# A change to a kernel

A Trainium2 kernel in Tile. Each change is traced through the code before it is run; then its result is given, and at the end why.

## The inputs

From the reference program:

~~~python
D_MODEL = 2048
BATCH = 1
SEQ = 256
DEPTH = 1
SSM_WIDTH = D_MODEL // 2
SSM_GROUP = 16
SSM_GROUPS = SSM_WIDTH // SSM_GROUP
SSM_STATE = 64
DT_MIN = 0.001
DT_MAX = 0.1
ATTN_HEADS = 8
HEAD_DIM = 128
ATTN_WIDTH = ATTN_HEADS * HEAD_DIM
MOBA_BLOCK = 256
MOBA_TOPK = 3
Q_BLOCK = 128
REL_BUCKETS = 32
REL_MAX_DIST = 128
D_FF = 4 * D_MODEL
N_MOD = 6
EPS = 1e-6
NEG_INF = -1e30
IN_WIDTH = SSM_WIDTH + 3 * ATTN_WIDTH + 2 * D_MODEL
kernel_name = "hybrid_s5_moba_gated_block"
_drawn_inputs = setup_inputs
def setup_inputs(seed: int = 0) -> dict:
    key = jax.random.key(seed)
    ks = jax.random.split(key, 24)
    f32 = jnp.float32
    nrm = lambda k, shape, s: jax.random.normal(k, shape, f32) * s
    n_idx = jnp.arange(SSM_STATE, dtype=f32)
    a_re = -0.5 + nrm(ks[4], (DEPTH, SSM_GROUPS, SSM_STATE), 0.01)
    a_im = math.pi * n_idx + nrm(ks[5], (DEPTH, SSM_GROUPS, SSM_STATE), 0.01)
    log_dt = jax.random.uniform(ks[6], (DEPTH, SSM_GROUPS), f32,
                                math.log(DT_MIN), math.log(DT_MAX))
    return {
        "x": nrm(ks[0], (BATCH, SEQ, D_MODEL), 1.0),
        "c": nrm(ks[1], (BATCH, D_MODEL), 1.0),
        "rel_bias": nrm(ks[2], (REL_BUCKETS, ATTN_HEADS), 0.5),
        "w_ada": nrm(ks[3], (DEPTH, D_MODEL, N_MOD * D_MODEL), 0.5 * D_MODEL ** -0.5),
        "b_ada": nrm(ks[7], (DEPTH, N_MOD * D_MODEL), 0.02),
        "norm_mix_g": 1.0 + nrm(ks[8], (DEPTH, D_MODEL), 0.02),
        "w_in": nrm(ks[9], (DEPTH, D_MODEL, IN_WIDTH), D_MODEL ** -0.5),
        "ssm_a_re": a_re,
        "ssm_a_im": a_im,
        "ssm_log_dt": log_dt,
        "ssm_b_re": nrm(ks[10], (DEPTH, SSM_GROUPS, SSM_STATE, SSM_GROUP), (2 * SSM_GROUP) ** -0.5),
        "ssm_b_im": nrm(ks[11], (DEPTH, SSM_GROUPS, SSM_STATE, SSM_GROUP), (2 * SSM_GROUP) ** -0.5),
        "ssm_c_re": nrm(ks[12], (DEPTH, SSM_GROUPS, SSM_GROUP, SSM_STATE), (2 * SSM_STATE) ** -0.5),
        "ssm_c_im": nrm(ks[13], (DEPTH, SSM_GROUPS, SSM_GROUP, SSM_STATE), (2 * SSM_STATE) ** -0.5),
        "ssm_d": nrm(ks[14], (DEPTH, SSM_WIDTH), 1.0),
        "w_glu": nrm(ks[15], (DEPTH, SSM_WIDTH, SSM_WIDTH), SSM_WIDTH ** -0.5),
        "b_glu": nrm(ks[16], (DEPTH, SSM_WIDTH), 0.02),
        "w_proj_ssm": nrm(ks[17], (DEPTH, SSM_WIDTH, D_MODEL), SSM_WIDTH ** -0.5),
        "w_proj_attn": nrm(ks[18], (DEPTH, ATTN_WIDTH, D_MODEL), ATTN_WIDTH ** -0.5),
        "w_out": nrm(ks[19], (DEPTH, D_MODEL, D_MODEL), D_MODEL ** -0.5),
        "norm_mlp_g": 1.0 + nrm(ks[20], (DEPTH, D_MODEL), 0.02),
        "w_ff1": nrm(ks[21], (DEPTH, D_MODEL, D_FF), D_MODEL ** -0.5),
        "w_ff2": nrm(ks[22], (DEPTH, D_FF, D_MODEL), D_FF ** -0.5),
        "norm_final_g": 1.0 + nrm(ks[23], (D_MODEL,), 0.02),
    }
def setup_inputs(seed=0):
    import zlib
    import numpy as np
    out = dict(_drawn_inputs(seed))
    spreads = {}
    factors = {'rel_bias': 3.412,
     'norm_mix_g': 8.0,
     'ssm_a_re': 64.0,
     'ssm_a_im': 64.0,
     'ssm_log_dt': 64.0,
     'ssm_b_re': 64.0,
     'ssm_b_im': 64.0,
     'ssm_c_re': 64.0,
     'ssm_c_im': 64.0,
     'w_glu': 2.732,
     'b_glu': 64.0,
     'norm_mlp_g': 6.184,
     'norm_final_g': 8.323}
    for name, (base, spread) in spreads.items():
        noise = np.random.default_rng([zlib.crc32(name.encode()), seed]).standard_normal(out[name].shape)
        drawn = base * np.exp(spread * noise) if base else spread * noise
        out[name] = __import__('jax').numpy.asarray(drawn.astype(out[name].dtype))
    for name, factor in factors.items():
        out[name] = (out[name] * factor).astype(out[name].dtype)
    return out
~~~

## The kernel

This version passes the check below. Parts that the changes do not touch are left out, as marked.

~~~python
import math
from contextlib import ExitStack, nullcontext
import numpy as np
import concourse.bacc as bacc
import concourse.bass as bass
import concourse.tile as tile
from concourse import mybir
from concourse.bass_utils import run_bass_kernel_spmd as _run
from concourse.masks import make_identity
F32 = mybir.dt.float32
F32R = mybir.dt.float32r
I32 = mybir.dt.int32
AF = mybir.ActivationFunctionType
OP = mybir.AluOpType
AX = mybir.AxisListType
P = 128
S = 256
D = 2048
KT = D // P
DFF = 8192
H = 8
EPS = 1e-6
NEG = -1e30
MAGIC = 12582912.0
LOG2E = 1.4426950408889634
LN2H = 0.693145751953125
LN2L = math.log(2.0) - LN2H
INV2PI = 1.0 / (2.0 * math.pi)
PI1 = 6.28125
PI2 = float(np.float32(np.round((2 * math.pi - PI1) * 2.0 ** 20) / 2.0 ** 20))
PI3 = 2 * math.pi - PI1 - PI2
SIN2PI = 2.0 * math.pi * (1.0 - 2.0 ** -21)
GELU_A = math.sqrt(0.044715)
GELU_B = math.sqrt(2.0 / math.pi)
VL = 383
OFF = 300
HOT = 4000
OF1 = 3000
SR1 = .27
# ... lines 40 to 57 stand in the diff
TW = 3
TF = 3
def _bucket_onehot():
    d = np.arange(256)
    nf = np.maximum(d, 1).astype(np.float32)
    large = 16 + (np.log(nf / np.float32(16)) / np.float32(math.log(8.0)) * np.float32(16)).astype(np.int32)
    b = np.where(d < 16, d, np.minimum(large, 31))
    oh = np.zeros((32, VL), np.float32)
    oh[b, 255 - d] = 1.0
    return oh
class Kern:
    def __init__(self, ctx, tc, a, out):
        self.tc, self.nc, self.a, self.out = tc, tc.nc, a, out
        e = ctx.enter_context
        self.cp = e(tc.tile_pool(name="cp", bufs=1))
        self.big = e(tc.tile_pool(name="big", bufs=1))
        self.wp = e(tc.tile_pool(name="wp", bufs=3))
        self.ps = e(tc.tile_pool(name="ps", bufs=1, space=bass.MemoryType.PSUM))
        self.dr = e(tc.tile_pool(name="dr", bufs=1, space=bass.MemoryType.DRAM))
        self.lanes = {}
# ... lines 78 to 89 stand in the diff
        return self.bank(name) if self.early else self.aux(name)
    def slot(self, tag, shape, dt=F32, name=None):
        return self.big.tile(shape, dt, name=name or tag, tag=tag, bufs=1)
    def after(self, ins=None):
        return self.tc.issue_after(ins.ins) if ins else nullcontext()
    def pin(self, ins):
        return self.tc.keep_in_program_order(ins)
    def idle(self, n):
        o = self.aux("unread")[:, 0:S]
        for _ in range(n):
            with self.after(self.adac):
                self.nc.tensor.matmul(o, self.whi[:, 0:P], self.whi[:, 0:S], start=True, stop=True)
    def lane(self, name, jobs, rate, credit=0.0):
        self.lanes[name] = [list(jobs), rate, credit]
    def pace(self, name, rate):
        self.lanes[name][1] = rate
    def step(self):
        for ln in self.lanes.values():
            ln[2] = min(ln[2] + ln[1], 3.0)
            while ln[0] and ln[2] >= 1.0:
                ln[2] -= 1.0
                ln[0].pop(0)()
    def flush(self, *names):
        for n in names or list(self.lanes):
            while self.lanes[n][0]:
                self.lanes[n][0].pop(0)()
    def load(self, src, kt, c0):
        w = self.wp.tile([P, 1024], F32, name="wraw", tag="wraw", bufs=7)
        if isinstance(kt, list):
            rows = src[kt[0] * P:(kt[0] + 2) * P, c0:c0 + 512].rearrange("(k p) c -> p k c", p=P)
            self.last = self.nc.sync.dma_start(w.rearrange("p (k c) -> p k c", k=2), rows)
        else:
            self.last = self.nc.sync.dma_start(w, src[kt * P:(kt + 1) * P, c0:c0 + 1024])
        return w
    def split(self, hi, lo, src):
        with self.after(self.hgate):
            h = self.nc.scalar.copy(hi, src)
        with self.after(self.gate):
            s = self.nc.vector.tensor_sub(lo, src, hi.bitcast(F32))
        self.done.append((s, h))
        return s
    def stream(self, src, kts, c0, homes=()):
        homes = list(homes)
        for kt in kts:
            with self.tc.high_priority(offset=OFF):
                w = self.load(src, kt, c0)
                if homes:
                    hi, lo = homes.pop(0)
                else:
                    hi = self.wp.tile([P, 1024], F32R, name="whi", tag="whi", bufs=4)
                    lo = self.wp.tile([P, 1024], F32R, name="wlo", tag="wlo", bufs=4)
                self.gate, self.hgate = self.gates.pop(0) if self.gates else (None, None)
                self.split(hi, lo, w)
                self.gate = self.hgate = None
            if not isinstance(kt, list):
                self.want(kt)
            yield kt, hi, lo
# ... lines 147 to 153 stand in the diff
            if i in mid:
                mid[i]()
            for blk in range(8):
                o = banks[blk // 2][:, (blk % 2) * S:(blk % 2 + 1) * S]
                c = slice(blk * P, (blk + 1) * P)
                st, sp = i == 0 and blk % 2 == 0, i == n - 1
                nc.tensor.matmul(o, hi[:, c], xh[:, kx, :], start=st, stop=False, skip_group_check=True)
                nc.tensor.matmul(o, hi[:, c], xl[:, kx, :], start=False, stop=False, skip_group_check=True)
                self.mm = nc.tensor.matmul(o, lo[:, c], xh[:, kx, :], start=False, stop=sp, skip_group_check=True)
                if blk == 3:
                    self.mid = self.mm
            self.whi = hi
# ... lines 166 to 172 stand in the diff
            for blk in range(4):
                for k, kt in enumerate(ks):
                    c = slice(512 * k + blk * P, 512 * k + (blk + 1) * P)
                    nc.tensor.matmul(banks[blk], hi[:, c], x2[:, :, kt, :], start=i + k == 0, stop=False,
                                     skip_group_check=True)
                    self.mm = nc.tensor.matmul(banks[blk][:, S:2 * S], lo[:, c], x2[:, 0, kt, :], start=False,
                                               stop=i == n - 1 and k == 1, skip_group_check=True)
# ... lines 180 to 186 stand in the diff
            u = (i,) + unit
            held.append(u)
            for t in range(2):
                if t and n - tail <= i < n - 1:
                    continue
                tk = slice(t * P, (t + 1) * P)
                for s in range(2):
                    o = banks[t * 2 + s]
                    c = slice(s * 512, (s + 1) * 512)
                    for q, kt, hi, lo in held if t else [u]:
                        kx = kt - koff
                        with self.after(prev if tail > 1 and i == n - 1 and t + s else None):
                            nc.tensor.matmul(o, xh[:, kx, tk], hi[:, c], start=q == 0, stop=False)
                            nc.tensor.matmul(o, xl[:, kx, tk], hi[:, c], start=False, stop=False)
                            self.mm = last = nc.tensor.matmul(o, xh[:, kx, tk], lo[:, c], start=False, stop=q == n - 1)
                    prev = last
                if t:
                    held = []
        return banks
    def ada_first(self, j, kt, done, home=None, gate=None):
        nc = self.nc
        n = 4 * (1 - j) + kt
        st = {}
        def load(i):
            if home is None:
                w = st[i] = self.wp.tile([P, 1024], F32, name="wraw", tag="wraw", bufs=7)
            else:
                w = st[i] = home[i]
            with self.after(self.last):
                ld = nc.sync.dma_start(w, self.a["wan"][j, kt, i])
            if self.early or home is not None:
                self.last = ld
        def total(i):
            w = st.pop(i).rearrange("p (k n) -> p k n", k=8)
            if i == 0:
                st["p"] = self.aux("adap")
            p = st["p"][:, 0:P]
            with self.after(None if self.early else gate):
                for k in range(8):
                    q = 32 * (k % 4)
                    m = nc.tensor.matmul(p[q:q + 32, :], self.cz[:, 8 * i + k, :], w[:, k, :], start=i == 0 and k < 4,
                                     stop=i == 1 and k > 3, tile_position=(0, q), skip_group_check=True)
            if i == 1:
                acc = self.s4[:, 512 + P * n:640 + P * n]
                self.acopy = nc.scalar.copy(acc, p)
                st["acc"], st["last"] = acc, m
        def fold(gate=None):
            pc = self.tmp("adac")
            with self.after(gate):
                self.adac = nc.tensor.matmul(pc[:, 0:1], st["acc"], self.ones[:, 0:1], start=True, stop=True)
            done(pc[:, 0:1])
        return ([(lambda i=i: load(i), lambda i=i: total(i)) for i in range(2)], fold, lambda: st["last"])
    def ada_job(self, vec, k0, n, done, ring=None):
        nc, v = self.nc, self.nc.vector
        pc = self.cp.tile([P, 2 * n], F32, name="pc", tag=f"pc{n}", bufs=3)
        st = {}
        def load(i):
            w = st[i] = ring.pop(0) if ring else self.wp.tile([P, 1024], F32, name="wraw", tag="wraw", bufs=7)
# ... lines 245 to 263 left out
            w = st[i] = self.wp.tile([P, 1024], F32, name="wraw", tag="wraw", bufs=7)
# ... lines 265 to 319 left out
    def ada_bcast(self, cols, dst, gate=None):
        p = self.aux("adab")
# ... lines 322 to 325 left out
        self.nc.scalar.copy(dst, p)
# ... lines 327 to 357 left out
    def load_x(self):
        self.x = self.slot("X16", [P, 2, D], name="x")
# ... lines 360 to 363 left out
    def rstd(self, ss, n, name):
# ... lines 365 to 368 left out
        nc.vector.tensor_scalar(v, ss, 1.0 / D, EPS, op0=OP.mult, op1=OP.add)
# ... lines 370 to 373 left out
        self.rs_last = nc.vector.scalar_tensor_tensor(s, t, 1.5, s, op0=OP.add, op1=OP.mult)
        return s
    def norm1(self):
        nc, v = self.nc, self.nc.vector
        x = self.x
        p = self.aux("ss")
# ... lines 380 to 387 left out
        v.tensor_scalar(w, p[:, 0:S], 1.0 / D, EPS, op0=OP.mult, op1=OP.add)
# ... lines 389 to 392 left out
        v.scalar_tensor_tensor(s, u, 1.5, s, op0=OP.add, op1=OP.mult)
# ... lines 394 to 397 left out
    def make_h1(self, k0, A, B, n=2):
# ... lines 399 to 404 left out
        self.split(self.ah[:, k0:k0 + n, :], self.al[:, k0:k0 + n, :], h[:, 0:n, :])
    def bias_prep(self):
# ... lines 407 to 413 left out
        p = self.aux("bv")
# ... lines 415 to 428 left out
    def bias_load(self):
# ... lines 430 to 432 left out
        for g in range(4):
            src = bass.AP(tensor=s.tensor, offset=s.offset + (P - 1 - 32 * g) * H,
                          ap=[[3 * P * H - H, 32], [1, S * H]])
            self.nc.gpsimd.dma_start(tz[32 * g:32 * g + 32], src)
    def exp_acc(self, x, name):
# ... lines 438 to 442 left out
        v.tensor_scalar(nn, xc, LOG2E, MAGIC, op0=OP.mult, op1=OP.add)
        v.tensor_scalar(nn, nn, MAGIC, None, op0=OP.subtract)
        v.scalar_tensor_tensor(r, nn, -LN2H, xc, op0=OP.mult, op1=OP.add)
        v.scalar_tensor_tensor(r, nn, -LN2L, r, op0=OP.mult, op1=OP.add)
        v.tensor_scalar(q, r, 1.0 / 5040, None, op0=OP.mult)
        for k in (720, 120, 24, 6, 2, 1):
            v.scalar_tensor_tensor(q, q, 1.0 / k, r, op0=OP.add, op1=OP.mult)
        v.tensor_scalar(n1, nn, 0.5, MAGIC, op0=OP.mult, op1=OP.add)
        v.tensor_scalar(n1, n1, MAGIC, None, op0=OP.subtract)
        v.tensor_sub(nn, nn, n1)
        for s, k in ((s1, n1), (s2, nn)):
            v.tensor_scalar(s, k, 127.0, MAGIC, op0=OP.add, op1=OP.add)
# ... lines 455 to 457 left out
    def ssm_params(self):
# ... lines 459 to 461 left out
        are, aim, ldt = par[:, 0:32], par[:, 32:64], par[:, 64:96]
        qq, s1, s2, _ = self.exp_acc(ldt, "dt")
        dt = tmp(0)
        v.scalar_tensor_tensor(dt, qq, 1.0, s1, op0=OP.add, op1=OP.mult)
# ... lines 466 to 472 left out
        v.scalar_tensor_tensor(mag, qq, 1.0, s1, op0=OP.add, op1=OP.mult)
# ... lines 474 to 476 left out
        v.scalar_tensor_tensor(em1, ss, -1.0, em1, op0=OP.add, op1=OP.add)
        n = tmp(5)
        r = tmp(6)
        v.tensor_scalar(n, th, INV2PI, MAGIC, op0=OP.mult, op1=OP.add)
        v.tensor_scalar(n, n, MAGIC, None, op0=OP.subtract)
        v.scalar_tensor_tensor(r, n, -PI1, th, op0=OP.mult, op1=OP.add)
        v.scalar_tensor_tensor(r, n, -PI2, r, op0=OP.mult, op1=OP.add)
        v.scalar_tensor_tensor(r, n, -PI3, r, op0=OP.mult, op1=OP.add)
# ... lines 485 to 487 left out
        v.tensor_scalar(n, self.g, MAGIC, MAGIC, op0=OP.add, op1=OP.subtract)
# ... lines 489 to 537 left out
    def ssm_cc(self):
        self.drain(8)
# ... lines 540 to 566 left out
    def ssm_build1(self, part):
        c = self.cmp
        if part == 1:
            self.drain(5)
# ... lines 571 to 575 left out
        elif part < 3:
# ... lines 577 to 580 left out
    def ssm_build2(self, i, b):
        nc = self.nc
        self.VT = self.bp.rearrange("p i j s c -> p i j (s c)")
        p = self.aux("trv")
# ... lines 585 to 589 left out
        nc.scalar.copy(self.VT[:, i, 8 * b:8 * b + 8, :], p.rearrange("q (k n) -> q k n", n=64))
# ... lines 591 to 597 left out
    def ssm_build4(self):
# ... lines 599 to 604 left out
        def spread(b):
            nr = self.tt[:, b % 2].rearrange("p (i j s c) -> p i j s c", i=2, s=4, c=16)
            for i in range(2):
                nc.scalar.copy(nr[:, i], self.cmp[:, 2 + i, 8 * b:8 * b + 8, None, :].to_broadcast([P, 8, 4, 16]))
        def block(b):
            nr = self.tt[:, b % 2].rearrange("p (i j s c) -> p i j s c", i=2, s=4, c=16)
            js = slice(8 * b, 8 * b + 8)
            p = self.aux("rk")
# ... lines 613 to 620 left out
            for s in range(4):
                o = self.RT[:, js, 16 * s:64]
                v.scalar_tensor_tensor(o, pv[:, :, 0:64 - 16 * s], self.rmask[:, s:s + 1], o, op0=OP.mult, op1=OP.add)
# ... lines 624 to 636 left out
    def pairs(self, kts):
        return [kts[i:i + 2] for i in range(0, len(kts), 2)]
    def make_h(self, x, kts, A, B, gate=None, to=None):
        nc = self.nc
        self.h_lo = []
        ah, al = to or (self.ah, self.al)
        for ks in self.pairs(kts):
# ... lines 644 to 650 left out
            for k, kt in enumerate(ks):
                if B is None:
# ... lines 653 to 657 left out
            self.h_lo.append(self.split(ah[:, o, :], al[:, o, :], h[:, 0:len(ks), :]))
    def attn1(self, h):
        nc, v = self.nc, self.nc.vector
        s = self.asc[:, h % 2, 0:384]
        qT, kT = self.qk[:, 0, h, :], self.qk[:, 1, h, :]
        p = self.aux("sco")
# ... lines 664 to 666 left out
        v.scalar_tensor_tensor(s[:, 0:128], p[:, 0:128], scale, self.tz[:, 128:256, h], op0=OP.mult, op1=OP.add)
        v.scalar_tensor_tensor(s[:, 128:384], p[:, 128:384], scale, self.tz[:, :, h], op0=OP.mult, op1=OP.add)
# ... lines 669 to 676 left out
    def attn2(self, h):
        nc = self.nc
        s, pT = self.asc[:, h % 2, 0:384], self.asc[:, h % 2, 384:768]
        p2 = self.aux("ptr")
        for i in range(3):
            nc.tensor.transpose(p2[:, i * P:(i + 1) * P], s[:, i * P:(i + 1) * P], self.ident)
        nc.scalar.copy(pT, p2[:, 0:384])
    def attn3(self, h):
        nc = self.nc
        pT = self.asc[:, h % 2, 384:768]
        p3 = self.aux("pav")
# ... lines 688 to 691 left out
        nc.scalar.copy(self.yatt[:, h, :], p3[:, 0:S])
# ... lines 693 to 711 left out
    def hop_in(self):
        self.U2 = self.slot("S4", [P, 4, 512], name="u2")
        self.hop(False, self.nc.gpsimd)
    def hop_out(self):
        self.yT = self.slot("S3", [P, 4, 8, 64], name="yT")
        self.hop(True, self.nc.gpsimd)
    def ssm_start(self):
        self.rw = self.slot("SV", [P, 4, 512], name="rw")
        self.sri = self.slot("S3", [P, 2, 2, 512], name="sri")
# ... lines 721 to 734 left out
    def ssm_in(self, b, tabs):
# ... lines 736 to 739 left out
        pr, pi = self.aux("vr"), self.aux("vi")
# ... lines 741 to 755 left out
    def ssm_scan(self, b):
# ... lines 757 to 760 left out
        for w in (wr, wi):
            v.tensor_tensor_scan(w, dk, w, 0.0, op0=OP.mult, op1=OP.add)
# ... lines 763 to 771 left out
    def ssm_ys(self, b):
        nc = self.nc
        p = self.aux("ys")
# ... lines 775 to 785 left out
        nc.scalar.copy(self.U2[:, b, :], p)
    def ssm_gelu(self):
        nc, v = self.nc, self.nc.vector
        for h in range(4):
# ... lines 790 to 793 left out
            v.scalar_tensor_tensor(t, t, 1.0, y, op0=OP.add, op1=OP.mult)
# ... lines 795 to 797 left out
    def body(self):
        nc, a, v = self.nc, self.a, self.nc.vector
        with self.hot():
            self.s4 = self.slot("S4", [P, 2048], name="s4")
# ... lines 802 to 809 left out
            x = self.x = self.slot("X16", [P, KT, S], name="xt")
            for i in range(4):
                nc.sync.dma_start(x[:, 4 * i:4 * i + 4, :], a["xt"][:, 4 * i:4 * i + 4, :])
            self.cz = self.tz0[:, 1536:2048].rearrange("p (k m) -> p k m", k=KT)
# ... lines 814 to 822 left out
        A1, B1 = self.col("A1", KT), self.col("B1", KT)
        A2, B2 = self.col("A2", KT), self.col("B2", KT)
        def fin_scale(vec, A, g, k0, n):
            s = slice(k0, k0 + n)
            def f(acc):
                v.tensor_add(A[:, s], acc, self.bada[vec][:, s])
                v.scalar_tensor_tensor(A[:, s], A[:, s], 1.0, g()[:, s], op0=OP.add, op1=OP.mult)
# ... lines 830 to 851 left out
        win = a["w_in"][0]
        with self.tc.high_priority(offset=OF1):
            self.norm1()
            a2 = self.slot("A2", [P, 2, KT, S], F32R, name="ah")
            self.ah, self.al = a2[:, 0], a2[:, 1]
            parts0 = modn(0)
            for units, fold, last in parts0:
                for ld, tot in units:
                    ld()
            totals(parts0)
            self.scale1(0, n=1)
            self.make_h1(0, A1, B1, 1)
            self.gates = [(None, self.acopy)]
            for i in range(4):
                self.ada_bcast(rc[:, 4 * i:4 * i + 4], self.cb[:, i * 512:(i + 1) * 512])
            self.ssm_params()
        hv, hq = [self.slot(n, [P, 4, 1024], name="ahm") for n in ("VT", "QT")]
        h4 = [self.slot(n, [P, 2, 1024], name="ahs") for n in ("RT", "S5")]
        regs = [h[:, i, :] for h in (hv, hq) for i in range(4)]
        homes = {1: regs[0:4], 2: regs[4:8], 3: [h[:, i, :] for h in h4 for i in range(2)]}
        def follow(kt):
            def f():
                with self.tc.high_priority(offset=OF1):
                    parts = modn(kt, homes[kt], (self.mid, self.mm))
                    for units, fold, last in parts:
                        for ld, tot in units:
                            ld()
                    self.scale1(kt, n=1)
                    totals(parts)
                    self.idle(8)
                    self.make_h1(kt, A1, B1, 1)
                    self.gates = [(None, self.acopy)] + ([(None, self.done[-1][1])] * 3 if kt == 3 else [])
            return f
        self.early = False
        self.qk = self.slot("S1", [P, 2, 8, S], name="qk")
        self.v = self.slot("SV", [P, 2, 1024], name="v")
        self.uT = self.slot("S3", [P, 4, 8, 64], name="uT")
        def qk_evac(i, banks, add):
            for b in range(4):
                d = self.qk[:, i, 2 * b:2 * b + 2, :]
                src = banks[b].rearrange("p (k s) -> p k s", s=S)
                if add:
                    v.tensor_add(d, d, src)
                else:
                    nc.scalar.copy(d, src)
        def v_evac(banks, add):
            for b in range(4):
                d = self.v[:, b // 2, (b % 2) * 512:(b % 2 + 1) * 512]
                if add:
                    v.tensor_add(d, d, banks[b])
                else:
                    nc.scalar.copy(d, banks[b])
        def u_evac(banks, add):
            for b in range(4):
                d = self.uT[:, :, 2 * b:2 * b + 2, :]
                src = banks[b].rearrange("p (k c s) -> p s k c", k=2, s=4)
                if add:
                    v.tensor_add(d, d, src)
                else:
# ... lines 911 to 927 stand in the diff
            v.tensor_add(s, acc, self.bada[vec][:, 4 * ch:4 * ch + 4])
            return s
        def fin_g1(ch):
            def f(acc):
                g1t[ch] = gcol(2, ch, acc)
            return f
        def g1_row(ch):
            while ch not in g1t:
                self.lanes["ada"][0].pop(0)()
            if ch == 0:
                g1t["t"] = self.slot("S4", [P, D], name="g1b")
# ... lines 939 to 945 stand in the diff
            elif which == 2:
# ... lines 947 to 952 stand in the diff
        def hjob(k0):
            def f():
                self.make_h1(k0, A1, B1)
                ready.append(k0)
                if k0 == 8:
                    self.lanes["ada"][1] = R2
                if k0 == 14:
                    self.lanes["ada"][1] = R3
                    self.lanes["ssm"][1] = SR2
            return f
        def want(kt):
            while kt // 2 >= len(ready):
                self.lanes["ada"][0].pop(0)()
        self.want = want
        nop = lambda: None
        units = []
        wide = [h[:, 2 * i:2 * i + 2, :].rearrange("p k c -> p (k c)") for h in (hv, hq) for i in range(2)]
        ring = wide * 3 + wide[2:4] * 6
        for k0 in range(4, KT, 2):
            units += mod1(k0, 2, ring) + [(None, hjob(k0))]
        free = {None: range(4)}
        free.update({i: (i + 4,) for i in range(8)})
        free.update({i: (i + 2,) for i in range(10, 22)})
        def drain(n):
# ... lines 977 to 982 stand in the diff
        self.lane("ada", [nop] * 3 + jobs[0:1] + [nop] * 2 + jobs[1:] + late, R1)
        self.lane("ssm", [nop] * SL + self.ssm_builds(), 1.0)
        for u in ((0, 0, 0), (1, 0, 0), (2, 0, 0), (3, 0, 0), (4, 0, 1), (3, 1, 1), (2, 1, 1), (1, 1, 1), (0, 1, 2),
                  (4, 2, 2), (3, 2, 2)):
            qkvu(*u)
            if u == (4, 0, 1):
                self.lanes["ssm"][1] = SR1
        self.want = lambda kt: None
        self.hop_in()
        self.flush("ssm")
        self.lanes["ada"][1] = R4
        self.bias_load()
# ... lines 995 to 1001 stand in the diff
        def start():
            self.ssm_start()
            tabs[0] = self.ssm_table(0)
        def scan(b):
            self.ssm_scan(b)
        bgl = []
        for b in range(4):
            bgl += [lambda b=b: self.ssm_in(b, tabs), lambda b=b: scan(b)]
            if b:
                bgl.append(lambda b=b: self.ssm_ys(b - 1))
        bgl.append(lambda: self.ssm_ys(3))
        bgl.append(self.ssm_gelu)
        bgl.append(self.hop_out)
        self.lane("m", self.attn_jobs() + [start], RAT, 1.0)
        self.lanes["ada"][1] = RS0
        def to_ssm():
# ... lines 1018 to 1038 stand in the diff
            self.split(yh[:, 2 * k:2 * k + 2], yl[:, 2 * k:2 * k + 2], self.yatt[:, 2 * k:2 * k + 2])
        def proj_attn(cg):
            banks = self.gemm_t(a["w_proj_attn"][0], range(8), cg * 1024, yh, yl)
            for b in range(4):
                d = gb[:, cg * 8 + 2 * b:cg * 8 + 2 * b + 2, :].rearrange("p k s -> p (k s)")
                v.tensor_mul(d, d, banks[b])
        proj_attn(0)
        self.lanes["ada"][1] = RPA
        yy = self.slot("VT", [P, 2, 8, S], F32R, name="yy")
        yT = self.yT.rearrange("p s k c -> p k s c")
        sc4 = lambda z: z.rearrange("p k (s c) -> p k s c", s=4)
        self.gate, self.hgate = self.done[-4]
        for k in range(4):
            self.split(sc4(yy[:, 0, 2 * k:2 * k + 2]), sc4(yy[:, 1, 2 * k:2 * k + 2]), yT[:, 2 * k:2 * k + 2])
        self.gate = self.hgate = None
        banks = self.gemm_t(a["w_glu"][0], range(8), 0, yy[:, 0], yy[:, 1])
        gg = self.slot("QT", [P, 2, 8, S], F32R, name="gg")
        sg = self.slot("S5", [P, 4, 2, S], name="sg")
        for b in range(4):
            t = sg[:, b]
            for k in range(2):
                nc.scalar.activation(t[:, k], banks[b][:, k * S:(k + 1) * S], AF.Sigmoid,
                                     bias=self.bglu[:, 2 * b + k:2 * b + k + 1])
            s = slice(2 * b, 2 * b + 2)
            v.tensor_mul(sc4(t), sc4(t), yT[:, s])
            self.split(gg[:, 0, s], gg[:, 1, s], t)
        proj_attn(1)
        m2 = self.slot("A2", [P, 2, KT, S], F32R, name="mh")
        mh, ml = m2[:, 0], m2[:, 1]
        for cg in range(2):
# ... lines 1069 to 1075 stand in the diff
                self.split(mh[:, s], ml[:, s], d)
        self.lane("x", self.load_x(), .25, -.5)
        self.lane("g1", [lambda ch=ch: g1_row(ch) for ch in range(4)], .25)
        self.lanes["ada"][1] = RWO
        x1 = self.x
        xs = self.slot("S1", [P, 2, D], name="xs")
        sq = self.col("sq", 8)
        for cg in range(2):
            if cg:
                self.pin(nc.scalar.activation(self.col("dum1", 1), self.eps, AF.Sqrt))
                hp = self.slot("T", [P, 2, 4, S], F32R, name="hp")
                self.lane("hp", [lambda k0=k0: self.make_h(x1, range(k0, k0 + 2), A2, None, self.mm, (hp[:, 0], hp[:, 1]))
                                 for k0 in (0, 2)], .25)
                self.lane("pace", [lambda: self.pace("ada", .8)] + [nop] * 9 + [lambda: self.pace("ada", .2)], 1.0)
            banks = self.gemm_n(a["w_out"][0], range(KT), cg * 1024, mh, ml, tail=TW if cg else 1)
            self.flush("x", "g1")
            if cg:
                self.flush("hp")
            with self.hot():
                for b in range(4):
                    t, c = b // 2, slice(cg * 1024 + (b % 2) * 512, cg * 1024 + (b % 2) * 512 + 512)
                    tmp = xs[:, t, c]
                    self.pin(v.tensor_mul(tmp, banks[b], g1t["t"][:, c]))
                    self.pin(v.tensor_add(x1[:, t, c], x1[:, t, c], tmp))
                    nc.scalar.activation(tmp, x1[:, t, c], AF.Square,
                                         accum_out=sq[:, t * 4 + cg * 2 + b % 2:t * 4 + cg * 2 + b % 2 + 1])
        def scale2(c, act, gate):
            for t in range(2):
                o, i_ = xs[:, t, c * 512:(c + 1) * 512], x1[:, t, c * 512:(c + 1) * 512]
                if t and act:
                    nc.scalar.activation(o, i_, AF.Copy, scale=rs2[:, t:t + 1])
                else:
                    with self.after(gate):
                        last = v.tensor_scalar(o, i_, rs2[:, t:t + 1], None, op0=OP.mult)
            return last
        with self.hot():
            ss2 = self.col("ss2", 2)
            self.pin(v.reduce_sum(ss2, sq.rearrange("p (t c) -> p t c", t=2), axis=AX.X))
            rs2 = self.rstd(ss2, 2, "r2")
            a2 = self.slot("A2", [P, 2, KT, S], F32R, name="h2h")
            self.ah, self.al = a2[:, 0], a2[:, 1]
            s0 = scale2(0, 0, None)
            s1 = scale2(1, 0, s0)
        self.gates = [(None, None)] * 4 + [(s1, self.sq_last)] * 2
        self.agate = s1
        b2r = self.slot("RT", [P, 512], name="b2r")
        wb = self.col("wb", 8)
        hs = {}
        def h_first():
            with self.hot():
                self.make_h(xs, range(0, 4), A2, B2, self.mm)
                hs["h0"] = self.h_lo[-1]
        def h_second():
            with self.hot():
                p = self.aux("rrow")
                for t in range(2):
                    with self.after(self.mm):
                        nc.tensor.matmul(p[:, t * P:(t + 1) * P], rs2[:, t:t + 1].to_broadcast([P, P]), self.ident,
                                         start=True, stop=True)
                nc.scalar.copy(self.R, p[:, 0:S])
# ... lines 1136 to 1138 left out
        g2b = self.slot("S3", [P, D], name="g2b")
# ... lines 1140 to 1150 left out
        def square(g, f, t, b):
            last = self.done[-1][1]
            for k in range(2):
# ... lines 1154 to 1156 left out
                if q is not None:
# ... lines 1158 to 1162 left out
        self.lane("act", [], 1.0)
        def ff1(g, k0=0, part=None):
            f = self.slot(("VT", "QT")[(1 - g if g < 2 else g) % 2], [P, 2, 8, S], F32R, name="ff")
            ffs[g] = f
            t = part if part is not None else self.slot(("T", "SV")[g % 2], [P, 4, 512], name="fr")
            for h in range(2):
                banks = self.gemm_d(w1, range(k0, KT), g * 1024 + 512 * h, a2)
                for b in range(4):
                    q = t[:, 2 * h + b // 2, (b % 2) * S:(b % 2 + 1) * S]
                    if part is not None:
                        v.tensor_add(q, q, banks[b][:, 0:S])
                        v.tensor_add(q, q, banks[b][:, S:2 * S])
                    else:
                        nc.scalar.copy(q, banks[b][:, S:2 * S])
                        v.tensor_add(q, q, banks[b][:, 0:S])
                self.flush("act")
                self.lane("act", [nop, nop] + [lambda b=b: square(g, f, t, b) for b in (2 * h, 2 * h + 1)], 1.0)
# ... lines 1180 to 1191 left out
                        v.scalar_tensor_tensor(o, o, rf, gfb[:, cc], op0=OP.mult, op1=OP.mult)
                    nc.sync.dma_start(self.out[0, t * P:(t + 1) * P, cc], o)
        def ff2(g):
            if g == 7:
                self.flush("act")
            f = ffs.pop(g)
            for cg in range(2):
                banks = self.gemm_n(w2, range(8 * g, 8 * g + 8), cg * 1024, f[:, 0], f[:, 1], koff=8 * g,
                                    tail=TF if g == 7 and cg else 1)
                for b in range(4):
                    t, c = b // 2, slice(cg * 1024 + (b % 2) * 512, cg * 1024 + (b % 2) * 512 + 512)
                    d = acc[:, t, c]
                    if g == 1:
                        nc.scalar.copy(d, banks[b])
                    elif g < 7:
                        v.tensor_add(d, d, banks[b])
                        if g == 6:
                            v.tensor_mul(d, d, g2b[:, c])
                            v.tensor_add(x1[:, t, c], x1[:, t, c], d)
                    else:
                        with self.hot():
                            v.tensor_mul(d, banks[b], g2b[:, c])
                            v.tensor_add(x1[:, t, c], x1[:, t, c], d)
                            nc.scalar.activation(d, x1[:, t, c], AF.Square,
                                                 accum_out=fq[:, t * 4 + cg * 2 + b % 2:t * 4 + cg * 2 + b % 2 + 1])
                        if cg == 0:
                            v.tensor_mul(x1[:, t, c], x1[:, t, c], gfb[:, c])
                        elif b % 2:
                            final(t)
        parts = []
        self.lanes["ada"][1] = 0.0
        for g in range(NP):
            part = self.slot(("S4", "T", "SV", "S5")[g], [P, 4, 512], name="part")
            if g:
                banks = self.gemm_t(w1, range(0, 8), g * 1024, self.ah, self.al)
            else:
                wh, wl = [self.slot(n, [P, 4, 1024], F32R, name="wf") for n in ("VT", "QT")]
                banks = self.gemm_t(w1, range(0, 4), 0, hp[:, 0], hp[:, 1], mid={2: h_first, 3: h_second},
                                    homes=[(wh[:, k, :], wl[:, k, :]) for k in range(4)])
            for b in range(4):
                if g:
                    nc.scalar.copy(part[:, b, :], banks[b])
                else:
                    with self.after(hs["h0"]):
                        v.tensor_mul(part[:, b, :].rearrange("p (k s) -> p k s", s=S),
                                     banks[b].rearrange("p (k s) -> p k s", s=S),
                                     self.R[:, None, :].to_broadcast([P, 2, S]))
            parts.append(part)
            if g == 0:
                self.lanes["ada"][1] = RM
                self.agate = None
            if g == 1:
                scale2(2, 0, self.done[-1][0])
                scale2(3, 0, self.done[-1][0])
                self.ada_bcast(B2[:, 0:4], b2r, self.mm)
        self.flush()
        self.lane("shift", self.ahead(self.shift_job(b2r, wb)), .34)
        for c in (2, 3):
# ... lines 1250 to 1255 stand in the diff
            else:
                ff1(g)
            if i == 0:
                continue
            if i == 1:
                acc = self.slot("S1", [P, 2, D], name="y2")
            if g == 3:
                gfb = self.slot("S5", [P, D], name="gfb")
                nc.gpsimd.dma_start(gfb, a["norm_final_g"].rearrange("(o d) -> o d", o=1).to_broadcast([P, D]))
            if g == 6:
                self.flush()
            ff2((1, 0, 2, 3, 4, 5, 6)[i - 1])
        with self.after(self.done[-1][1]):
            nc.scalar.activation(self.col("dum2", 1), self.eps, AF.Sqrt)
        ff2(7)
_INS = ["x", "c", "rel_bias", "w_in", "w_glu", "w_proj_ssm", "w_proj_attn", "w_out", "w_ff1", "w_ff2", "norm_final_g"]
def _layouts(i):
    f = lambda n: np.asarray(i[n])[0]
    cols = [f("norm_mix_g").reshape(16, P), f("norm_mlp_g").reshape(16, P), f("b_glu").reshape(8, P),
            f("b_ada").reshape(96, P)]
    rep2 = lambda z: np.repeat(z.reshape(32, 2), 64, axis=1)
    d = np.broadcast_to(f("ssm_d").reshape(32, 2, 1, 16), (32, 2, 4, 16)).reshape(32, P)
    spar = [f("ssm_a_re").reshape(32, P), f("ssm_a_im").reshape(32, P), rep2(f("ssm_log_dt")), d]
    b = [f("ssm_b_" + s).reshape(32, 2, 64, 16).transpose(1, 2, 0, 3).reshape(P, 32, 16) for s in ("re", "im")]
    c = [f("ssm_c_" + s).reshape(32, 2, 16, 64).transpose(1, 3, 0, 2).reshape(P, 32, 16) for s in ("re", "im")]
    return {"xt": f("x").T.reshape(KT, P, S).transpose(1, 0, 2), "wat": f("w_ada").T,
            "cols": np.concatenate(cols).T, "spar": np.concatenate(spar).T,
            "ccol": f("c").reshape(KT, P).T,
            "wan": np.stack([f("w_ada")[:, j * D:j * D + 512].reshape(2, 8, P, 4, P).transpose(3, 0, 2, 1, 4)
                             .reshape(4, 2, P, 1024) for j in (0, 1)]),
            "w1t": f("w_ff1")[0:512, 0:1024].T.reshape(4, 2, P, 512).transpose(0, 2, 1, 3).reshape(4, P, 1024),
            "bt": np.stack(b, 1), "ct": np.stack(c, 1)}
def kernel(**inputs):
    nc = bacc.Bacc("TRN2", target_bir_lowering=False, num_devices=1, dynamic_dma_scratch_size=4096)
    arrays, aps = {}, {}
    host = {n: np.ascontiguousarray(inputs[n]) for n in _INS}
    host.update({n: np.ascontiguousarray(z) for n, z in _layouts(inputs).items()})
    host["onehot"] = _bucket_onehot()
    for name, arr in host.items():
        arrays[f"in_{name}_dram"] = arr
        aps[name] = nc.dram_tensor(f"in_{name}_dram", arr.shape, mybir.dt.from_np(arr.dtype),
                                   kind="ExternalInput").ap()
    out = nc.dram_tensor("out_0_dram", (1, S, D), F32, kind="ExternalOutput").ap()
    with tile.TileContext(nc, schedule_with_timeline_sim=True) as tc, ExitStack() as ctx:
        Kern(ctx, tc, aps, out).body()
    r = _run(nc, [arrays], core_ids=[0])
    return r.results[0]["out_0_dram"]
~~~

## The check

Each version is built for the chip and then run in the instruction-level simulator with its race detector on. The run must end, and the outputs must be finite and agree with the reference within bounds. A version can fail by a data race, a semaphore race, a deadlock, NaN or inf, wrong values, a read of memory that it has not written, or a refusal by the build. The simulator fills memory that was never written with NaN and refuses most reads of bytes that still belong to an earlier tile. Tile gives a tile its slot at its first write; tiles of one tag take their slots in the order in which the code first writes them, while other ready work may be reordered; a deadlock over slots is found when the kernel is built.

## Change 1, to the kernel above

~~~diff
--- before.py
+++ after.py
@@ -40,18 +40,19 @@
 SR2 = 1.4
 SC = 1.0
 NS = 2
-SL = 18
-R1 = .92
+SL = 21
+R1 = .76
 R2 = .56
 R3 = .0
 R4 = .5
 RS0 = .6
 RS1 = .3
 RS2 = .3
+RS3 = .7
 GR = (4, 6, 6)
 RAT = 1.5
 RSS = .43
-RPA = .95
+RPA = .75
 RWO = .6
 RM = 1.05
 NP = 4
@@ -78,12 +79,20 @@
         self.early = True
         self.last = self.gate = self.hgate = self.agate = None
         self.gates = []
+        self.turn = None
         self.done = []
         self.want = lambda kt: None
     def hot(self):
         return self.tc.high_priority(offset=HOT)
     def bank(self, name):
         return self.ps.tile([P, 512], F32, name=name, tag="mm", bufs=5)
+    def four(self, name):
+        if self.turn is None:
+            return [self.bank(f"{name}{b}") for b in range(4)]
+        self.turn = not self.turn
+        if self.turn:
+            return [self.bank(f"{name}{b}") for b in range(4)]
+        return [self.bank(f"{name}0")] + [self.aux(f"{name}{b}") for b in range(1, 4)]
     def aux(self, name):
         return self.ps.tile([P, 512], F32, name=name, tag="ax", bufs=3)
     def tmp(self, name):
@@ -147,7 +156,7 @@
             self.step()
     def gemm_t(self, src, kts, c0, xh, xl, koff=0, mid={}, homes=()):
         nc = self.nc
-        banks = [self.bank(f"pt{b}") for b in range(4)]
+        banks = self.four("pt")
         n = len(kts)
         for i, (kt, hi, lo) in enumerate(self.stream(src, kts, c0, homes)):
             kx = kt - koff
@@ -166,7 +175,7 @@
         return banks
     def gemm_d(self, src, kts, c0, x2):
         nc = self.nc
-        banks = [self.bank(f"pd{b}") for b in range(4)]
+        banks = self.four("pd")
         pairs = self.pairs(list(kts))
         n = len(pairs)
         for i, (ks, hi, lo) in enumerate(self.stream(src, pairs, c0)):
@@ -180,7 +189,7 @@
         return banks
     def gemm_n(self, src, kts, c0, xh, xl, koff=0, tail=1):
         nc = self.nc
-        banks = [self.bank(f"pn{b}") for b in range(4)]
+        banks = self.four("pn")
         n = len(kts)
         held, prev = [], None
         for i, unit in enumerate(self.stream(src, kts, c0)):
@@ -911,17 +920,24 @@
                     nc.scalar.copy(d, src)
         gpart = {}
         def g_evac(banks, add):
-            if add:
-                self.ga = self.slot("X16", [P, KT, S], name="ga")
-            else:
+            if not add:
                 gpart["p"] = self.slot("S4", [P, 8, S], name="gp")
             for b in range(4):
                 s = slice(2 * b, 2 * b + 2)
                 src = banks[b].rearrange("p (k s) -> p k s", s=S)
                 if add:
-                    v.tensor_add(self.ga[:, s, :], gpart["p"][:, s, :], src)
+                    v.tensor_add(self.ga[:, 8 + 2 * b:10 + 2 * b, :], gpart["p"][:, s, :], src)
                 else:
                     nc.scalar.copy(gpart["p"][:, s, :], src)
+        def g2_evac(banks, add):
+            self.drain(4)
+            for b in range(4):
+                d = self.ga[:, 2 * b:2 * b + 2, :]
+                src = banks[b].rearrange("p (k s) -> p k s", s=S)
+                if add:
+                    v.tensor_add(d, d, src)
+                else:
+                    nc.scalar.copy(d, src)
         g1t = {}
         def gcol(vec, ch, acc):
             s = self.cp.tile([P, 4], F32, name="gc", tag=f"gc{ch}", bufs=1)
@@ -939,7 +955,7 @@
             self.ada_bcast(g1t[ch], g1t["t"][:, ch * 512:(ch + 1) * 512])
         late = self.ahead(mod2(0) + sum([self.ada_job(2, 4 * ch, 4, fin_g1(ch)) for ch in range(4)], [])
                           + mod2(1) + mod2(2) + mod2(3))
-        def qkvu(which, g0, g1):
+        def qkvu(which, g0, g1, mid={}):
             kts = range(groups[g0][0], sum(groups[g1]))
             if which < 2:
                 qk_evac(which, self.gemm_t(win, kts, 1024 + 1024 * which, self.ah, self.al), g0)
@@ -947,6 +963,8 @@
                 v_evac(self.gemm_n(win, kts, 3072, self.ah, self.al), g0)
             elif which == 4:
                 g_evac(self.gemm_t(win, kts, 4096, self.ah, self.al), g0)
+            elif which == 5:
+                g2_evac(self.gemm_t(win, kts, 5120, self.ah, self.al, mid=mid), g0)
             else:
                 u_evac(self.gemm_t(win, kts, 0, self.ah, self.al), g0)
         ready = [0, 2]
@@ -977,6 +995,7 @@
             while len(ready) < n:
                 self.lanes["ada"][0].pop(0)()
         self.drain = drain
+        self.ga = self.x
         self.lane("second", [follow(kt) for kt in (1, 2, 3)], 1.0)
         self.lane("xr", [nop] * 3 + [lambda k0=k0: self.scale1(k0, self.done[-1][0]) for k0 in range(4, KT, 2)], .5)
         jobs = self.ringed(units, free)
@@ -995,7 +1014,7 @@
         qkvu(1, 2, 2)
         qkvu(2, 2, 2)
         ga = self.ga
-        self.asc = ga[:, 8:14, :].rearrange("p k s -> p (k s)").rearrange("p (i n) -> p i n", i=2)
+        self.asc = self.slot("S4", [P, 2, 768], name="asc")
         self.yatt = self.slot("S5", [P, 8, S], name="yatt")
         gb = self.slot("S1", [P, KT, S], name="gb")
         tabs = {}
@@ -1018,21 +1037,21 @@
             self.flush("m")
             self.lane("m", bgl, RSS)
             self.lanes["ada"][1] = RS1
-        for i in range(1, 4):
-            if i == 3:
+        qkvu(5, 0, 2, {8: to_ssm})
+        for i in range(2):
+            if i:
                 self.lanes["ada"][1] = RS2
-            dst, c0 = ((ga, 4096), (ga, 5120), (gb, 6144), (gb, 7168))[i]
-            banks = self.gemm_t(win, range(KT), c0, self.ah, self.al, mid={8: to_ssm} if i == 1 else {})
+            banks = self.gemm_t(win, range(KT), 6144 + 1024 * i, self.ah, self.al)
             for b in range(4):
-                nc.scalar.copy(dst[:, (i % 2) * 8 + 2 * b:(i % 2) * 8 + 2 * b + 2, :],
+                nc.scalar.copy(gb[:, i * 8 + 2 * b:i * 8 + 2 * b + 2, :],
                                banks[b].rearrange("p (k s) -> p k s", s=S))
         self.flush("m")
-        self.lanes["ada"][1] = RS2
+        self.lanes["ada"][1] = RS3
         def sig(t, q):
             d = t[:, 4 * q:4 * q + 4, :].rearrange("p k s -> p (k s)")
             with self.after(self.done[-1][1]):
                 nc.scalar.activation(d, d, AF.Sigmoid)
-        self.lane("sig", [lambda t=t, q=q: sig(t, q) for t in (gb, ga) for q in range(4)], 1.0)
+        self.lane("sig", [lambda t=t, q=q: sig(t, q) for t, q in [(gb, q) for q in range(4)] + [(ga, q) for q in (2, 3, 0, 1)]], 1.0)
         yh = self.slot("SV", [P, 8, S], F32R, name="yh")
         yl = self.slot("T", [P, 8, S], F32R, name="yl")
         for k in range(4):
@@ -1069,7 +1088,7 @@
             banks = self.gemm_t(a["w_proj_ssm"][0], range(8), cg * 1024, gg[:, 0], gg[:, 1])
             for b in range(4):
                 s = slice(cg * 8 + 2 * b, cg * 8 + 2 * b + 2)
-                d = ga[:, s, :]
+                d = ga[:, 8 - 8 * cg + 2 * b:10 - 8 * cg + 2 * b, :]
                 dk = d.rearrange("p k (c s) -> p k s c", s=4)
                 v.tensor_mul(dk, dk, banks[b].rearrange("p (k s c) -> p k s c", k=2, s=4))
                 v.tensor_add(d, d, gb[:, s, :])
@@ -1250,6 +1269,7 @@
             self.make_h(xs, range(4 * c, 4 * c + 4), A2, B2)
         self.lane("ada", late2, 0.3)
         acc = None
+        self.turn = False
         for i, g in enumerate((1, 0, 2, 3, 4, 5, 6, 7)):
             if g < NP:
                 ff1(g, 8 if g else 4, parts[g])
~~~

### Trace

1. The hunks in order.
- Constants: `SL`, `R1` and `RPA` change and `RS3` is new. These set lane pacing only.
- `self.turn = None` and `four`: four PSUM banks, either all tag "mm" (5 bufs) or one "mm" plus three "ax" (3 bufs).
- `gemm_t`, `gemm_d` and `gemm_n` take their banks from `four`.
- `g_evac`: no longer creates an "X16" tile; it writes `self.ga[:, 8 + 2 * b:10 + 2 * b, :]`. New `g2_evac` writes `ga[:, 0:8]`.
- `qkvu`: a `mid` argument and case 5 (columns 5120).
- `self.ga = self.x`: the gate lives in the `xt` tile of tag "X16".
- `self.asc`: from a view of `ga[:, 8:14, :]` to its own tile, tag "S4", `[P, 2, 768]`.
- The three-trip gate loop becomes `qkvu(5, 0, 2, {8: to_ssm})` plus two trips for `gb`.
- `sig` order is changed; the `w_proj_ssm` index into `ga` has its halves swapped.
- `self.turn = False` before the last feed-forward loop.

2. Constants. `step` uses rates only to decide when a job is popped, and `want`, `drain` and `flush` force jobs that are needed. `RS3` is defined before `self.lanes["ada"][1] = RS3`. Nothing follows from these lines alone.

3. `four`. With `turn` None it gives four "mm" banks, as the replaced lines did. After `self.turn = False`, the first call flips to True (four "mm"), and the second flips to False (one "mm", three "ax"). For i = 0, `ff1(1)` calls `gemm_d` twice: h = 0 gets mm ×4, h = 1 gets the fifth mm and ax ×3. From i = 1, each pass calls four times, so the alternation holds. Each tile is `[P, 512]` F32, exactly 2 KiB, one bank; 5 + 3 = 8 banks in all. The gemm code indexes `banks[0..3]` without regard to tag.
Question: can an "ax" tile of a lane job issued inside such a gemm block it? That tile waits for the evacuation, while the gemm's own matmuls can be scheduled past it; whether the job also holds a "wraw" buffer rests on `ada_job` lines left out. This stays a small open risk.

4. `self.ga = self.x`. At that point `self.x` is `self.slot("X16", [P, KT, S], name="xt")`, the same shape as the former `ga`. Question: does the gate overwrite x columns still needed? `g_evac` with add runs for (4, 2, 2), after (0, 1, 2), whose kts run to `sum(groups[2])`. With `GR = (4, 6, 6)` that is 16, if `groups` follows it (its line is left out). `want(15)` pops until `len(ready)` exceeds 7, so `hjob(14)` has been emitted. The later write to the same tile is ordered after those reads by Tile's tracking. For `qkvu(5, 0, 2, ...)` `g0` is 0, so it copies, and `drain(4)` returns at once with eight entries. `load_x` later takes a new "X16" tile, which must wait for the last `ga` access, as it did for the former `ga`. Closed.

5. Column mapping. Columns 4096 land in `ga[:, 8:16]`, columns 5120 in `ga[:, 0:8]`. `w_proj_ssm` with cg = 0, b = 0 uses `8 - 0 + 0 : 10`, the 4096 half; cg = 0, b = 3 uses 14:16. With cg = 1, b = 0 it uses 0:2, and b = 3 uses 6:8. The `gb` index keeps `s`, 0:8 then 8:16. `sig` visits all eight quarters, those of the 4096 half first for `ga`. The two `gb` trips use 6144 and 7168 into halves 0 and 1. Values agree.

6. `asc` in tag "S4". `slot` passes `bufs=1`, so S4 has a single place. Its tiles by code order: `s4`; `gp` from `g_evac` (written at (4, 0, 1), read at (4, 2, 2)); then `self.hop_in()`, which runs
`self.U2 = self.slot("S4", [P, 4, 512], name="u2")` and `self.hop(False, self.nc.gpsimd)`;
then, after `qkvu(1, 2, 2)` and `qkvu(2, 2, 2)`, `self.asc = self.slot("S4", [P, 2, 768], name="asc")`. The size 1536 words is below S4's 2048, so space does not grow. The `.rearrange` views disappear but `self.asc[:, h % 2, 0:384]` and `[..., 384:768]` still fit.

7. Suspicion: is `U2` still alive when `asc` is first written? `asc` is first written in `attn1`: `v.scalar_tensor_tensor(s[:, 0:128], p[:, 0:128], scale, ...)`, a job of `self.lane("m", self.attn_jobs() + [start], RAT, 1.0)`. `U2` is still accessed by `ssm_ys`: `nc.scalar.copy(self.U2[:, b, :], p)`, reached through `bgl`, which `to_ssm` installs only after `self.flush("m")`. So in code order `U2` is created before attention and used after it. A slot is freed only after all accessors of its tile.

8. Does `U2` take its slot at `hop_in`, or only at the first `ssm_ys`? The body of `hop` is left out. The printed lines bear on it: `hop_in` makes `U2` directly before `hop(False, ...)`, as `hop_out` makes `yT` directly before `hop(True, ...)`; and `ssm_start` takes tag "S3" for `sri`, the tag of `uT`, so the u data must have left S3 by then. The tile made for it is `U2`. The reading that fits is that `hop(False)` fills `U2` from `uT`. If it only staged data elsewhere, `asc` and `U2` could follow each other, which leaves a small opening.

9. With `U2` filled at `hop_in`, follow the wait. The first `attn1` DVE write needs S4, that is, the release of `U2`. That release needs `ssm_ys(0)` to `ssm_ys(3)` and what follows. `ssm_ys` takes `self.aux("ys")`, and `ssm_in` takes `self.aux("vr"), self.aux("vi")`, tag "ax" with three buffers, first written in code order.
Ahead of them in that order stand head 0's `sco`, `ptr` and `pav`. `ptr` is written by `nc.tensor.transpose(p2[...], s[...], self.ident)`, which reads `s`, a slice of `asc`. So `ptr` cannot be written before `asc` has its slot, and "vr", "vi" and "ys" cannot be written before `ptr`. Hence `asc` waits for `U2`, `U2` for `ssm_ys`, `ssm_ys` for its "ax" tile, and that tile for `ptr`, which waits for `asc`. The circle closes.

10. Could reordering escape it? Other ready work may move, but first writes of one tag may not pass each other. A second circle supports the first: `rw` uses tag "SV", the tag of `self.v`, the attention values. `attn3`'s left-out lines presumably read `self.v`, so `rw` would wait for attention too. The former code had no such circle at this point, since `asc` lay in the X16 tile while `U2` held S4.

11. Remaining places. `g1b` takes S4 later, in the lane "g1" after `hop_out`; it adds no new conflict beyond the queue behind `U2`. `yatt` in S5 is unchanged. The `to_ssm` call at `mid[8]` still precedes the 5120 evacuation, so attention is emitted before it.

12. Weighing. The X16 reuse and the half swap close; the PSUM alternation is a minor open risk late in the kernel. The asc tile in S4 comes first and does not depend on timing: a one-place tag is asked for by attention while the SSM input that outlives attention holds it. The forecast is a slot deadlock found at build time, reserved only for the unseen body of `hop`.

Verdict before the run: it deadlocks (chance of passing: 7 in 100).

### Result

The version deadlocked.

~~~text
DeadlockException: Deadlock detected!
Tile rw_3826 (needed by I-3965, InstTensorTensor from kernel.py::757) is waiting for a slot of tag 'SV' of pool 'big' (bufs=1); all of that tag's slots are held by v_315.
Tile tbl_3828 (needed by I-3830, InstTensorTensor from kernel.py::735) is waiting for a slot of tag 'T' of pool 'big' (bufs=1); all of that tag's slots are held by tz_3052.
Tile asc_3378 (needed by I-3418, InstTensorScalarPtr from kernel.py::676) is waiting for a slot of tag 'S4' of pool 'big' (bufs=1); all of that tag's slots are held by u2_2943.
Tile gb_3380 (needed by I-4900, InstTensorCopy from kernel.py::1046) is waiting for a slot of tag 'S1' of pool 'big' (bufs=1); all of that tag's slots are held by qk_314.
Tile pt1_4905 (needed by I-4920, InstMatmult from kernel.py::169) is waiting for a slot of tag 'mm' of pool 'ps' (bufs=5); all of that tag's slots are held by pt0_4185, pt0_4904, pt1_4186, pt2_4187, pt3_4188.
Tile whi_5133 (needed by I-5135, InstTensorCopy from kernel.py::135) is waiting for a slot of tag 'whi' (without tag= or offset=, a tile's tag is its name) of pool 'wp' (bufs=4); all of that tag's slots are held by whi_4910, whi_4940, whi_5020, whi_5053.
Tile wraw_5308 (needed by I-5309, InstDMACopy from kernel.py::256) is waiting for a slot of tag 'wraw' (without tag= or offset=, a tile's tag is its name) of pool 'wp' (bufs=7); all of that tag's slots are held by wraw_5048, wraw_5131, wraw_5161, wraw_5191, wraw_5194, wraw_5248, wraw_5278.
If the tiles on a line above must be live at the same time, raise bufs= for their tag or give some of them another tag.
  line 1319, in kernel: with tile.TileContext(nc, schedule_with_timeline_sim=True) as tc, ExitStack() as ctx:
~~~

## Trying a fix

Step 9 found this: asc_3378 waits for S4, held by u2_2943, and rw_3826 waits for SV, held by v_315. Attention scratch needs bytes idle until to_ssm has emitted attention; ga[:, 0:6] qualifies, since g2_evac fills ga[:, 0:8] only afterwards.

~~~diff
--- before.py
+++ after.py
@@ -1015,5 +1015,5 @@
         qkvu(2, 2, 2)
         ga = self.ga
-        self.asc = self.slot("S4", [P, 2, 768], name="asc")
+        self.asc = ga[:, 0:6, :].rearrange("p k s -> p (k s)").rearrange("p (i n) -> p i n", i=2)
         self.yatt = self.slot("S5", [P, 8, S], name="yatt")
         gb = self.slot("S1", [P, KT, S], name="gb")
~~~

Six columns of 256 words give the same 2 by 768 scratch and ask for no slot, so attention no longer waits for u2. The earlier x reads precede it, and mid[8] emits all attention before g2_evac writes columns 0:8; the 4096 gate in 8:16 stays untouched. The remaining risk is a hidden fault in the alternating PSUM tags or an unseen user of ax or x; the printed order makes passing likely. Chance of passing: 85 in 100.

The patched version passed the check.

The run confirms that the build finds slots for all tiles and that the outputs agree; the patched version was not run on a chip. The patch cures the fault and gives up only asc's own tile, so the 5120 evacuation must again follow attention's last use of those bytes. "Step 9 found this" covers the wait for S4; `rw` on SV is step 10's circle. That x is no longer read there rests partly on left-out lines. No run tested the PSUM alternation alone.

## Why change 1 failed

The rule, from `slot`, which passes `bufs=1`, and from the message: work must not ask for a one-place tag when the last users of that tag's holder wait for that same work. Before the change, attention's scratch was a view of `ga` in X16, so it asked for no place of its own and U2 could hold S4 alone.

On a chip. The build stops while the instructions are being ordered, so no program exists and nothing reaches a chip.

The trace in hindsight. Steps 6 and 7 decided it: one S4 place, U2 made before asc and used after attention.

Step 8 rested on the left-out body of `hop`; the message settles it by naming U2 as the holder of S4. Step 9's closing limb through the "ax" tiles has no line in the message; the limb it does show is step 10's "second circle", with the wait for tag T besides. Step 10's "presumably read `self.v`" was a guess that the message supports.

Step 3's doubt about the PSUM alternation and step 4's reuse of X16 are answered for the check by the patched version, which keeps both.

To carry over. When a scratch tile moves from a view of another tile into a tag with `bufs=1`, list that tag's tiles in order of first write and check that the holder's last user does not wait, through data or through the slots of any other tag, on the work that needs the new tile.
